# A change to a kernel

A Trainium2 kernel in raw Bass. Each change is traced through the code before it is run; then its result is given, and at the end why.

## The inputs

From the reference program:

~~~python
D_MODEL = 1024
BATCH = 1
SEQ = 512
DEPTH = 2
GRID_W = 64
CTX_LEN = 256
EPS = 1e-6
F_MIN = 1e-6
A_HEAD_DIM = 128
A_HEADS = D_MODEL // (2 * A_HEAD_DIM)
A_WIDTH = A_HEADS * A_HEAD_DIM
HGRN_CHUNK = 64
B_GROUPS = 4
B_WIDTH = D_MODEL - A_WIDTH
B_GROUP_DIM = B_WIDTH // B_GROUPS
B_CHUNK = 128
EV_IN = 5 * A_WIDTH + 2 * B_WIDTH
C_WIDTH = D_MODEL // 4
C_GROUPS = 4
C_GROUP_DIM = C_WIDTH // C_GROUPS
MLA_V_DIM = 128
MLA_HEADS = (D_MODEL - C_WIDTH) // MLA_V_DIM
MLA_NOPE = 128
MLA_ROPE = 64
MLA_QK = MLA_NOPE + MLA_ROPE
Q_LORA = 384
KV_LORA = 256
OD_IN = C_WIDTH + Q_LORA + KV_LORA + MLA_ROPE
ROPE_THETA = 10000.0
ATTN_BLOCK = 128
D_FF = 2816
CONV_W = 3
DEPTH_2 = 1
DN_HEADS = 8
DN_DK = 128
DN_DV = 128
DN_QK_WIDTH = DN_HEADS * DN_DK
DN_WIDTH = DN_HEADS * DN_DV
CONV_K = 4
CHUNK = 64
DIL_CONFIGS = ((128, 1), (512, 4), (2048, 16))
HEADS_PER_GROUP = 4
ATTN_HEADS = HEADS_PER_GROUP * len(DIL_CONFIGS)
ATTN_HEAD_DIM = 64
N_IN = sum(IN_SPLITS)
def setup_inputs(seed=0):
    out = dict(first_inputs(seed))
    for name, value in second_inputs(seed + 1).items():
        if name != "x":
            out[name + "_2"] = value
    return out
def setup_inputs(seed=0):
    import zlib
    import numpy as np
    out = dict(_drawn_inputs(seed))
    spreads = {}
    factors = {'ctx': 6.292,
     'norm_mix_w': 7.522,
     'norm_ffn_w': 6.319,
     'ev_onorm_w': 8.0,
     'ev_vnorm_w': 8.0,
     'ev_bs': 3.466,
     'od_qa_norm_w': 8.0,
     'od_w_qb': 2.769,
     'od_kva_norm_w': 8.0,
     'od_q_norm_w': 8.0,
     'od_k_norm_w': 8.0,
     'ffn_conv_b': 8.0,
     'norm_w_2': 7.359,
     'ada_b_2': 8.0,
     'a_log_2': 2.986,
     'dn_norm_w_2': 8.0,
     'final_norm_w_2': 2.781}
    for name, (base, spread) in spreads.items():
        noise = np.random.default_rng([zlib.crc32(name.encode()), seed]).standard_normal(out[name].shape)
        drawn = base * np.exp(spread * noise) if base else spread * noise
        out[name] = jnp.asarray(drawn.astype(out[name].dtype))
    for name, factor in factors.items():
        out[name] = (out[name] * factor).astype(out[name].dtype)
    return out
~~~

## The kernel

This version passes the check below. Parts that the changes do not touch are left out, as marked.

~~~python
import concourse.bass as bass
from concourse import mybir
from contextlib import ExitStack
F32 = mybir.dt.float32
F32R = mybir.dt.float32r
ALU = mybir.AluOpType
ACT = mybir.ActivationFunctionType
AX = mybir.AxisListType
P = 128
D = 1024
DT = D // P
CTX = 256
# ... lines 13 to 39 left out
    def keep_busy(self, out, n):
        for _ in range(n):
            self.nc.tensor.matmul(out, self.ident[:, :], self.ident[:, :], start=True, stop=True)
    def signals(self, stage, names):
        new = [self.nc.alloc_semaphore(f"{stage}_{n}") for n in names.split()]
        self.current = self.current + new
        return new
# ... lines 47 to 53 left out
def even(n, a, b):
    return [a + (k + 0.5) * (b - a) / n for k in range(n)]
def merged(*times):
    turns = [(at, t) for t, own in enumerate(times) for at in own]
    return [t for _, t in sorted(turns)]
def weave(order, *programs):
    for t in order:
        next(programs[t], None)
    for program_ in programs:
        for _ in program_:
            pass
class Side:
    def __init__(self, K, c, name, w_t, w_first, first, n, rows, scratch, bias, mod, buffers=None):
        nc = self.nc = K.nc
        self.w_t, self.w_first, self.first, self.n = w_t, w_first, first, n
        self.rows, self.scratch, self.bias, self.mod = rows, scratch, bias, mod
        self.vecs = rows.shape[1]
        self.raw, self.sum = buffers if buffers is not None else (
            c.enter_context(nc.sbuf_tensor(f"{name}_side_raw", [P, 2, D], F32)),
            c.enter_context(nc.sbuf_tensor(f"{name}_side_sum", [P, 2, self.vecs], F32)))
        loaded0, loaded1, self.summed, self.biased = K.signals(
            name, "side_loaded0 side_loaded1 side_summed side_biased")
        self.loaded = [loaded0, loaded1]
# ... lines 77 to 104 left out
        self.K, self.hi, self.lo, self.x, self.segs, self.scales, self.waits = K, hi, lo, x, segs, scales, waits
        self.first = []
        at = 0
        for a, b, scale, shift in segs:
# ... lines 109 to 117 left out
        pair, last = self.PAIR, self.first[-1]
# ... lines 119 to 122 left out
        order = [seg[3] for seg in self.segs] if len(self.segs) > 1 else [self.segs[0][3]] * 2
# ... lines 124 to 126 left out
        for wait in self.waits:
            dve.wait_ge(*wait)
        for out, weight, scale in self.scales:
            nc.vector.tensor_scalar(out, scale, 1.0, None, ALU.add).then_inc(self.one_more, 1)
        for n, (out, weight, scale) in enumerate(self.scales):
# ... lines 132 to 143 left out
        for first, (a, b, scale, shift) in zip(self.first, self.segs):
# ... lines 145 to 155 left out
        for first, (a, b, scale, shift) in zip(self.first, self.segs):
# ... lines 157 to 161 left out
    def __init__(self, K, c, name, w, n, kt, rhs_hi, rhs_lo, t0, T, on_act, on_dve, nxt, extra="", side=None,
                 rms_of=None, acc=None, after=None, split_turn=1, parts=1, then=1, ready=None, scaled=None,
                 makes=None, square=None, rms_ps=None):
        nc = K.nc
        self.K, self.name, self.w, self.n, self.kt, self.T, self.t0 = K, name, w, n, kt, T, t0
        self.nxt, self.side, self.rms_of, self.after, self.parts = nxt, side, rms_of, after, parts
# ... lines 168 to 192 left out
        self.slots = (n + 1) * kt
# ... lines 194 to 196 left out
        K.split_ahead = self.then
# ... lines 198 to 235 left out
        K, n = self.K, self.n
# ... lines 237 to 242 left out
        for _ in range(self.slots):
            yield
    def act(self, act):
        K, nc = self.K, self.K.nc
        def split(i):
            if i >= self.n + self.then:
                return
            g, width = self.tile(i)
            act.wait_ge(K.w_loaded[g % 2], 16 * (g // 2 + 1))
            for wait in self.matmuls_done(i - 2):
                act.wait_ge(*wait)
            nc.scalar.activation(K.whi[:, g % 2, 0:width], K.raw[:, g % 2, 0:width], ACT.Copy).then_inc(K.hi_done, 1)
# ... lines 255 to 281 left out
        K, nc = self.K, self.K.nc
        def split(i):
            if i >= self.n + self.then:
                return
            g, width = self.tile(i)
            dve.wait_ge(K.hi_done, g + 1)
            for wait in self.matmuls_done(i - 2):
                dve.wait_ge(*wait)
            nc.vector.tensor_tensor(K.wlo[:, g % 2, 0:width], K.raw[:, g % 2, 0:width],
                                    K.whi[:, g % 2, 0:width].bitcast(F32), ALU.subtract).then_inc(K.lo_done, 1)
# ... lines 292 to 318 left out
        K, nc = self.K, self.K.nc
# ... lines 320 to 375 left out
def product(K, name, w, n, kt, rhs_hi, rhs_lo, t0, T, on_act, on_dve, nxt, extra="", side=None, rms_of=None,
            busy=0):
# ... lines 378 to 400 left out
def copy_out(K, dst, func, others=()):
# ... lines 402 to 414 left out
def model_norm(K, name, x, t0, T, mods, hi=None, lo=None, plain=None, work=None,
               rows=None, given=True):
# ... lines 417 to 424 left out
        squared, total, logged, rooted, scaled, hi_done, rows_in = K.signals(
            name, "squared total logged rooted scaled hi_done rows_in")
# ... lines 427 to 493 left out
        last = g.K.nc.scalar.activation(dst[:, a:b], dst[:, a:b], ACT.Identity, bias=g.K.shift[:, i % 2, v:v + 1])
    last.then_inc(signal, 1)
def times_roots(g, dve, dst, i):
    K, nc = g.K, g.K.nc
# ... lines 498 to 513 left out
        self.K, self.T, self.conv_w, self.conv_b = K, T, conv_w, conv_b
# ... lines 515 to 613 left out
    def act(self, act):
        act.wait_ge(self.up, 1)
        self.nc.scalar.activation(self.lb[:, 1, :], self.lb[:, 0, :], ACT.Exp).then_inc(self.e_done, 1)
    def dve_first(self, dve):
        self.nc.vector.tensor_tensor(self.lb[:, 0, :], self.lb_cols, self.lb_cols, ALU.subtract).then_inc(self.up, 1)
    def dve(self, dve):
        nc, lb = self.nc, self.lb
        dve.wait_ge(self.e_done, 1)
        nc.vector.reciprocal(lb[:, 2, :], lb[:, 1, :]).then_inc(self.p_inv, 1)
        dve.wait_ge(self.p_inv, 1)
        nc.vector.tensor_tensor(lb[:, 2, :], lb[:, 1, :], lb[:, 2, :], ALU.mult).then_inc(self.p_done, 1)
        dve.wait_ge(self.p_done, 1)
        nc.vector.tensor_tensor(lb[:, 3, :], lb[:, 2, :], lb[:, 2, :], ALU.subtract).then_inc(self.lb_done, 1)
        dve.wait_ge(self.lb_done, 1)
        nc.vector.tensor_scalar(lb[:, 4, :], lb[:, 3, :], -1.0, 1.0, ALU.mult, ALU.add).then_inc(self.ready, 1)
# ... lines 629 to 633 left out
        self.K, self.A, self.x, self.cols, self.mod, self.scale = K, A, x, cols, mod, scale
# ... lines 635 to 637 left out
        G = self.GROUPS
# ... lines 639 to 646 left out
        K.split_ahead = 2
    def sp(self, sp):
        K, A = self.K, self.A
# ... lines 650 to 667 left out
        K, nc, x = self.K, self.nc, self.x
# ... lines 669 to 680 left out
        def split(g):
            act.wait_ge(K.w_loaded[g], 16)
            nc.scalar.activation(K.whi[:, g, 0:D], K.raw[:, g, 0:D], ACT.Copy).then_inc(K.hi_done, 1)
# ... lines 684 to 699 left out
        nc.scalar.activation(rstd, rstd, ACT.Exp, scale=-0.5).then_inc(self.rooted, 1)
# ... lines 701 to 711 left out
        K, nc, x, mod = self.K, self.nc, self.x, self.mod
# ... lines 713 to 747 left out
        def split(g):
            dve.wait_ge(K.hi_done, g + 1)
            nc.vector.tensor_tensor(K.wlo[:, g, 0:D], K.raw[:, g, 0:D], K.whi[:, g, 0:D].bitcast(F32),
                                    ALU.subtract).then_inc(K.lo_done, 1)
# ... lines 752 to 762 left out
        K, nc = self.K, self.nc
# ... lines 764 to 808 left out
    H = A_HEADS
# ... lines 810 to 818 left out
        scaled, floored, turned, v_back = K.signals("pj", "scaled floored turned v_back")
# ... lines 820 to 840 left out
        flow = Flow(K, c, "qvz", w, 4 * H, DT, h_hi, h_lo, 0, TOK, [(0, take)], [(1, forget)], nxt, side=side,
                    acc=acc, ready=[[(start.lo_done, k + 1)] for k in range(DT)])
# ... lines 843 to 864 left out
        order = merged(even(flow.slots, 0, flow.slots),
                       even(2 * n_chunks, (2 * H + 1) * DT, (4 * H - 1) * DT))
# ... lines 867 to 891 left out
        self.K, self.q, self.v, self.z, self.masks_in = K, q, v, z, masks_in
        H = A_HEADS
        self.NL = NL = len(JOINED)
        self.W = W = H * CHUNK
        self.steps, self.first = TOK // CHUNK, CTX // CHUNK
# ... lines 897 to 903 left out
        self.k, self.S, self.state = ([taken(f"{n}{d}", 1, work)[:, 0, :] for d in range(2)]
                                      for n in ("k", "S", "state"))
        self.kt = taken("kt", 1, work)[:, 0, :]
        self.eb_end = [c.enter_context(nc.sbuf_tensor(f"gl_eb_end{d}", [P, H], F32)) for d in range(2)]
        bank = [c.enter_context(nc.psum_tensor(f"gl_bank{m}", [P, 512], F32)) for m in range(4)]
# ... lines 909 to 950 left out
        nc, H, NL, W = self.nc, A_HEADS, self.NL, self.W
# ... lines 952 to 962 left out
        def sums(n):
            d = n % 2
            dve.wait_ge(self.logged, n + 1)
            for h in range(H):
                order = slice(None, None, -1) if d else slice(None)
                b = self.of_z(n)[:, h, order]
                last = nc.vector.tensor_tensor_scan(b, self.K.ones[:, :], b, 0.0, ALU.mult, ALU.add)
            last.then_inc(self.summed, 1)
# ... lines 971 to 1059 left out
        nc, NL = self.nc, self.NL
# ... lines 1061 to 1090 left out
        nc, H, NL = self.nc, A_HEADS, self.NL
# ... lines 1092 to 1151 left out
    TURNS = 12
    def __init__(self, K, c, ws_in, bs_in, weights, out, work, taken):
        nc = self.nc = K.nc
        self.K, self.out, self.weights, self.ws_in, self.bs_in = K, out, weights, ws_in, bs_in
# ... lines 1156 to 1180 left out
        at, _, width = f.banks[part]
# ... lines 1182 to 1196 left out
        nc, K, H = self.nc, self.K, self.HALF
# ... lines 1198 to 1225 left out
        nc, K, H = self.nc, self.K, self.HALF
# ... lines 1227 to 1267 left out
    def dve(self, dve):
        nc, H = self.nc, self.HALF
        for g in range(B_GROUPS):
            for _ in range(6):
                yield
            dve.wait_ge(self.rooted, g + 1)
            nc.vector.scalar_tensor_tensor(out=self.gb[g % 2], in0=self.gb[g % 2], scalar=self.weights[:, g:g + 1],
                                           in1=self.roots, op0=ALU.mult, op1=ALU.mult).then_inc(self.normed, 1)
            for _ in range(6):
                yield
def recurrence_and_mix(K, A, h_hi, h_lo, q, v, z, y_mlp, weights, x, nxt):
    nc = K.nc
    with ExitStack() as c:
# ... lines 1281 to 1293 left out
        flow = Flow(K, c, "uv", A["ev_uv"], 2 * B_GROUPS, DT, h_hi, h_lo, 0, TOK,
                    [(0, cm.gelus)], [(2, cm.gate)],
                    nxt, acc=[c.enter_context(nc.psum_tensor(f"uv_acc{j}", [P, 512], F32)) for j in range(3)], parts=2)
# ... lines 1297 to 1301 left out
        order = merged(flow_times, gl.times(0, 8, 14.3), mix_times)
# ... lines 1303 to 1318 left out
    TURNS = 8
    def __init__(self, K, c, o, g, weights, y_mlp, hi, lo):
        nc = self.nc = K.nc
        self.K, self.o, self.g, self.weights, self.y_mlp, self.hi, self.lo = K, o, g, weights, y_mlp, hi, lo
# ... lines 1323 to 1328 left out
        nc, H, o = self.nc, A_HEADS, self.o
# ... lines 1330 to 1349 left out
        nc, H, o = self.nc, A_HEADS, self.o
# ... lines 1351 to 1373 left out
    def pe(self, pe):
        nc, H = self.nc, A_HEADS
        for h in range(H):
            yield
            if h >= 2:
                pe.wait_ge(self.logged, h - 1)
            self.K.keep_busy(self.ps[h % 2][:, 0:P], (0, 8, 5, 3)[h])
            pe.wait_ge(self.squared, h + 1)
            for col, width in ((256, 256), (512, 512)):
                last = nc.tensor.matmul(self.ps[h % 2][:, col:col + width], self.K.ones[:, :],
                                        self.sq[:, h % 2, col - 256:col - 256 + width], start=True, stop=True)
            last.then_inc(self.total, 1)
            for _ in range(self.TURNS - 1):
                yield
def layer0(K, nc, A, x, x_back, col, cols, mods, mod0, scale1, y_hi, y_lo):
    E = Arena(nc, "st")
# ... lines 1390 to 1392 left out
    with ExitStack() as even_:
        def ev(n, shape, dt=F32, where=even_):
            return where.enter_context(nc.sbuf_tensor("ev_" + n, shape, dt))
        H = A_HEADS
# ... lines 1397 to 1449 left out
    raw, sums = E.at("side_raw", E.ROWS + 12 * D, [P, 2, D]), E.at("side_sum", E.ROWS + 20 * D, [P, 2, 2])
    K.shift = E.at("shift", E.ROWS + 20 * D + 32, [P, 2, 2])
# ... lines 1452 to 1458 left out
        rows_in, rows_done = K.signals("f0", "rows_in rows_done")
# ... lines 1460 to 1494 left out
        order = merged(*times, even(9, begin2 - 2 * t8l + 4, begin2 + 2 * t8))
# ... lines 1496 to 1544 left out
def program(nc, A, out, taps):
    with ExitStack() as ctx:
        K = Core(nc, ctx)
        K.ident = K.keep("ident", [P, P])
        K.ones = K.keep("ones", [P, P])
        K.ones64 = K.keep("ones64", [P, P])
        K.eps = K.keep("eps", [P, 1])
# ... lines 1552 to 1563 left out
        E = Arena(nc, "mid")
# ... lines 1565 to 1705 left out
    def act(self, act):
        nc, NT = self.nc, self.NT
        for m in range(2 * NT):
            yield
            act.wait_ge(self.by_channel, m + 1)
            nc.scalar.activation(self.chan[:, m, :], self.ps_c[:, 0:2 * P],
                                 ACT.Copy).then_inc(self.taken, 1)
        for f in range(2):
            for _ in range(NT):
                yield
            act.wait_ge(self.done, f + 1)
            nc.scalar.activation(self.hi[:, f, :], self.ps_y[:, :], ACT.Copy).then_inc(self.hi_done, 1)
        yield
        yield
    def dve(self, dve):
        for _ in range(3 * self.NT):
            yield
        for f in range(2):
            dve.wait_ge(self.hi_done, f + 1)
            self.nc.vector.tensor_tensor(self.lo[:, f, :], self.ps_y[:, :], self.hi[:, f, :].bitcast(F32),
                                         ALU.subtract).then_inc(self.lo_done, 1)
            for _ in range(self.NT if f == 0 else 2):
                yield
# ... lines 1729 to 1742 left out
    def pe(self, pe):
        pe.wait_ge(self.loaded, 32)
        for i, (tile, waits) in enumerate(self.jobs):
            for wait in waits:
                pe.wait_ge(*wait)
            if i:
                pe.wait_ge(self.by_sin, i)
            self.nc.tensor.matmul(self.ps[:, :], self.sw[:, :], tile, start=True, stop=True).then_inc(self.swapped, 1)
            for _ in range(self.TURNS):
                yield
    def dve(self, dve):
        nc = self.nc
        for i, (tile, waits) in enumerate(self.jobs):
            yield
            if i:
                dve.wait_ge(self.done, i)
            dve.wait_ge(self.swapped, i + 1)
            nc.vector.tensor_tensor(self.other[:, :], self.ps[:, :], self.tab[:, 1, :], ALU.mult).then_inc(self.by_sin, 1)
            nc.vector.tensor_tensor(tile, tile, self.tab[:, 0, :], ALU.mult).then_inc(self.by_cos, 1)
            yield
            dve.wait_ge(self.by_sin, i + 1)
            dve.wait_ge(self.by_cos, i + 1)
            nc.vector.tensor_tensor(tile, tile, self.other[:, :], ALU.add).then_inc(self.done, 1)
            yield
# ... lines 1767 to 1804 left out
class LatentAttention:
# ... lines 1806 to 1812 left out
        def sb(n, shape):
            return c.enter_context(nc.sbuf_tensor("la_" + n, shape, F32))
# ... lines 1815 to 1862 left out
    def dve(self, dve):
# ... lines 1864 to 1880 left out
        def lower(h):
# ... lines 1882 to 1919 left out
def layer1(K, nc, A, x, col, mods, scale2, od, y_hi, y_lo):
    with ExitStack() as odd:
        def sb(n, shape, dt=F32, where=odd):
            return where.enter_context(nc.sbuf_tensor("od_s_" + n, shape, dt))
# ... lines 1924 to 1933 left out
        with ExitStack() as c:
# ... lines 1935 to 1940 left out
            def keys(act, f, i, part):
# ... lines 1942 to 2012 left out
def late(K, nc, A, x, col, mods, scale2, mod2, y_hi, y_lo):
    E = Arena(nc, "late")
    pairs, rows = E.at("pairs", 0, [P, 3, LAT]), E.at("rows", 12 * LAT, [P, 1, D])
    raw, scratch = E.at("side_raw", 12 * LAT + 4 * D, [P, 2, D]), E.at("scratch", 12 * LAT + 12 * D, [P, D])
    sums = E.at("side_sum", 12 * LAT + 16 * D, [P, 2, 1])
# ... lines 2018 to 2023 left out
    with ExitStack() as c:
# ... lines 2025 to 2028 left out
        rows_in, rows_done = K.signals("f1", "rows_in rows_done")
# ... lines 2030 to 2066 left out
def layout1(np, I, A, blocks):
# ... lines 2068 to 2080 left out
    A["dft_c"] = np.concatenate([np.kron(np.eye(2), np.cos(a)), np.kron(np.eye(2), np.sin(a))],
                                axis=1).astype(np.float32)
# ... lines 2083 to 2096 left out
DN_HEADS = 8
NG = 2
GH = DN_HEADS // NG
DN_SCALE = float(P) ** -0.5
class NormPieces:
# ... lines 2102 to 2107 left out
    def act(self, act):
        for k in range(DT):
            act.wait_ge(self.scaled, k + 1)
            self.nc.scalar.activation(self.hi[:, k, :], self.work[:, k, :], ACT.Identity,
                                      bias=self.shift[:, k:k + 1]).then_inc(self.hi_done, 1)
    def dve(self, dve):
        nc = self.nc
        def lower(k):
# ... lines 2116 to 2129 left out
class Projections:
    def __init__(self, K, c, w, h_hi, h_lo, ab, dst, taps_w, a_log, dt_bias, by_token, nxt, ready):
# ... lines 2132 to 2134 left out
        def sb(n, shape):
            return c.enter_context(nc.sbuf_tensor("dq_" + n, shape, F32))
# ... lines 2137 to 2153 left out
    def take(self, act, f, i):
# ... lines 2155 to 2293 left out
def delta_projections(K, norm, w, h_hi, h_lo, ab, dst, taps_w, a_log, dt_bias, by_token, nxt):
    with ExitStack() as c:
        p = Projections(K, c, w, h_hi, h_lo, ab, dst, taps_w, a_log, dt_bias, by_token, nxt, norm.waits())
# ... lines 2297 to 2317 left out
class Fills:
    def __init__(self, full, empty, per_turn, emptied_per_turn=None):
        self.full, self.empty = full, empty
        self.per_turn, self.emptied = per_turn, emptied_per_turn or per_turn
    def wait_full(self, eng, turn, k):
        eng.wait_ge(self.full, turn * self.per_turn + k)
    def wait_empty(self, eng, turn, k):
        eng.wait_ge(self.empty, turn * self.emptied + k)
JOINS = (2, 4, 8, 16, 32, 64, 128)
def delta_rule(K, qkv, by_token, consts, join_masks, spare, cst, make_flow):
    nc = K.nc
    H, W, NL = DN_HEADS, GH * P, len(JOINS)
    TURNS = LAT // CHUNK
# ... lines 2331 to 2337 stand in the diff
        low, attn, grow, lowt, part, X, XT, kend, state = S
# ... lines 2339 to 2361 stand in the diff
            return colv.unsqueeze(2).to_broadcast([P, GH, P])
        def over_heads(m):
            return m.unsqueeze(1).to_broadcast([P, GH, P])
        def src(part_, G, s):
            return qkv[:, part_ * H + G * GH:part_ * H + (G + 1) * GH, s * CHUNK:(s + 1) * CHUNK]
        def one(part_, G, s, h):
            return qkv[:, part_ * H + G * GH + h, s * CHUNK:(s + 1) * CHUNK]
        def decay(G, s):
            return by_token[:, s, G * GH:(G + 1) * GH]
        def beta(G, s):
            return by_token[:, s, H + G * GH:H + (G + 1) * GH]
        def hc(h):
            return slice(h * P, (h + 1) * P)
        def in_order(begin, product_in, change, finish):
            def half(G, s, between):
                for n in range(1, NL):
                    product_in(G, s, n)
                    yield
                    for piece, o, so in between[2 * n - 2:2 * n - 1]:
                        piece(o, so)
                    yield
                    change(G, s, n)
# ... lines 2384 to 2407 stand in the diff
                sp.dma_start(cst, consts).then_inc(loaded, 16)
                sp.dma_start(joins[:, :, :], join_masks).then_inc(loaded, 16)
# ... lines 2410 to 2425 stand in the diff
                    nc.scalar.activation(attn[G][:, :], bank[G][1][:, :], ACT.Exp).then_inc(B[G].empty, 1)
                    Dk[G].wait_full(act, s, 1)
                    nc.scalar.activation(grow[G][:, :], bank[G][3][:, :], ACT.Exp).then_inc(Dk[G].empty, 1)
                def lower(G, s):
                    C[G].wait_full(act, s, 2)
# ... lines 2431 to 2447 stand in the diff
                    nc.vector.memset(state[G][:, :], 0.0).then_inc(turn_done[G], 1)
                dve.wait_ge(loaded, 32)
                def columns(G, s):
                    dve.wait_ge(turn_done[G], s + 1)
# ... lines 2452 to 2466 stand in the diff
                    C[G].wait_full(dve, s, 1)
                    nc.vector.tensor_tensor(low[G][:, :], low[G][:, :], bank[G][2][:, :],
                                            ALU.mult).then_inc(C[G].empty, 1)
                    C[G].wait_empty(dve, s, 1)
                    nc.vector.tensor_tensor(v3(low[G][:, :]), v3(low[G][:, :]), per_head(beta(G, s)),
                                            ALU.mult).then_inc(low2[G], 1)
                def queries(G, s):
                    dve.wait_ge(mask_q[G], s + 1)
                    Dk[G].wait_full(dve, s, 2)
                    nc.vector.tensor_tensor(attn[G][:, :], attn[G][:, :], bank[G][3][:, :],
                                            ALU.mult).then_inc(Dk[G].empty, 1)
                    Dk[G].wait_empty(dve, s, 1)
# ... lines 2479 to 2489 stand in the diff
                    nc.vector.tensor_tensor(src(2, G, s), v3(bank[G][3][:, :]), per_head(beta(G, s)),
                                            ALU.mult).then_inc(Dk[G].empty, 1)
# ... lines 2492 to 2523 stand in the diff
                    else:
# ... lines 2525 to 2530 stand in the diff
                                            ALU.mult).then_inc(C[G].empty, 1)
# ... lines 2532 to 2546 stand in the diff
                    last.then_inc(then, 1)
                def turn_over(out, t, then):
# ... lines 2549 to 2561 stand in the diff
                    each_head(bank[G][1], lambda h: g_after[G][:, h, :], lambda h: upto, B[G].full)
                    if G == 1 and s == 0:
# ... lines 2564 to 2570 stand in the diff
                    each_head(bank[G][3], lambda h: one(1, G, s, h), lambda h: one(0, G, s, h), Dk[G].full)
                def lower(G, s):
                    pe.wait_ge(low2[G], s + 1)
                    C[G].wait_empty(pe, s, 1)
                    turn_over(bank[G][2], lambda h: low[G][:, hc(h)], C[G].full)
                def keys(G, s):
                    Dk[G].wait_empty(pe, s, 2)
                    turn_over(bank[G][3], lambda h: one(1, G, s, h), Dk[G].full)
# ... lines 2579 to 2617 stand in the diff
                    elif s < TURNS - 1:
                        Dk[0].wait_empty(pe, s + 1, 4)
                    else:
                        pe.wait_ge(turn_done[0], TURNS + 1)
                    for h in range(GH):
                        nc.tensor.matmul(bank[G][2][:, hc(h)], state[G][:, hc(h)], grow[G][:, hc(h)], start=True,
                                         stop=False)
                        last = nc.tensor.matmul(bank[G][2][:, hc(h)], one(2, G, s, h), attn[G][:, hc(h)],
# ... lines 2626 to 2633 stand in the diff
        nc = self.nc = K.nc
        self.K, self.g, self.qkv, self.mask, self.o, self.lse = K, g, qkv, mask, out, lse
        self.NB = NB = LAT // P
        self.WB = 2 * P if g == 0 else P
        self.WS = WS = NB * self.WB
        self.slots = 2 * self.TURNS
        def sb(n, shape):
            return c.enter_context(nc.sbuf_tensor(f"da{g}_{n}", shape, F32))
        self.msk = sb("msk", [P, WS])
        self.qs, self.ks, self.vs, self.vt = (sb(n, [P, LAT]) for n in ("qs", "ks", "vs", "vt"))
        self.p, self.pt = sb("p", [P, 2, WS]), sb("pt", [P, 2, WS])
# ... lines 2645 to 2756 left out
    def pe(self, pe):
        nc, K, g, NB, WB = self.nc, self.K, self.g, self.NB, self.WB
        ident = K.ident[:, :]
        def block_of(t, b):
            return t[:, b * P:(b + 1) * P]
        for u in range(2):
# ... lines 2763 to 2771 left out
            for b in range(NB):
                first = b if g else max(b - 1, 0)
# ... lines 2774 to 2808 left out
            for b in range(NB):
                for r in range(2):
                    last = nc.tensor.matmul(self.ps_l[64 * r:64 * r + 64, b * P:(b + 1) * P], self.lrow[:, r, b, :],
                                            ident, start=True, stop=True)
# ... lines 2813 to 2900 left out
class NormedReadout:
# ... lines 2902 to 2912 left out
    def sums(self, i):
        return self.ps[:, (i % 6) * LAT:(i % 6 + 1) * LAT]
# ... lines 2915 to 2958 left out
    def dve(self, dve):
# ... lines 2960 to 2973 left out
        def lower(m):
# ... lines 2975 to 2989 left out
def second(K, nc, A, out, x, col, mods, scale1):
    with ExitStack() as body:
        def sb(n, shape, dt=F32, where=body):
            return where.enter_context(nc.sbuf_tensor("s2_" + n, shape, dt))
        E = Arena(nc, "s2")
# ... lines 2995 to 3005 left out
        with ExitStack() as dn:
            by_token = sb("by_token", [P, LAT // CHUNK, 2 * DN_HEADS], F32, dn)
# ... lines 3008 to 3039 left out
        with ExitStack() as at:
# ... lines 3041 to 3050 left out
            sig = sb("sig", [P, 2, LAT], F32, at)
# ... lines 3052 to 3077 left out
            def lower(dve, g, i):
# ... lines 3079 to 3082 left out
            with ExitStack() as c:
# ... lines 3084 to 3091 left out
                g3 = Flow(K, c, "pgb", A["gate_b"], DT, DT, h_hi, h_lo, 0, LAT, [(0, sigmoid), (2, upper)],
                          [(0, gate_b), (2, lower)], (A["w_out2"], DT), "used summed_up in_upper in_lower", acc=acc,
                          after=g2, then=2)
# ... lines 3095 to 3126 left out
def layout2(np, I, A, blocks):
# ... lines 3128 to 3136 left out
    for g in range(3):
        A[f"da{g}"] = blocks(at[:, 0:3, g].reshape(D, 768))
    A["da_z"] = blocks(at[:, 3].reshape(D, 768))
    A["gate_a"] = blocks(w[:, 7184:8208])
    A["gate_b"] = blocks(w[:, 8208:9232])
    A["proj_a"] = blocks(I["w_proj_a_2"][0])
    A["proj_b"] = blocks(I["w_proj_b_2"][0])
    A["w_out2"] = blocks(I["w_out_2"][0])
# ... lines 3145 to 3151 stand in the diff
    none = np.full((P, P), off)
    A["da_mask0"] = np.concatenate([m for b in range(4) for m in ((before if b else none), own)],
                                   axis=1).astype(np.float32)
    cls = np.where((r >= t) & (r % 4 == t % 4), 0, off)
    A["da_mask12"] = np.stack([np.tile(own, 4), np.tile(cls, 4)]).astype(np.float32)
def layout0(np, A):
    qg, vz = A["ev_qg"], A["ev_vz"]
    half = A_HEADS * P
# ... lines 3160 to 3259 left out
~~~

## The check

Each version is built for the chip and then run in the instruction-level simulator with its race detector on. The run must end, and the outputs must be finite and agree with the reference within bounds. A version can fail by a data race, a semaphore race, a deadlock, NaN or inf, wrong values, a read of memory that it has not written, or a refusal by the build. The simulator fills memory that was never written with NaN and refuses most reads of bytes that still belong to an earlier tile. The race detector takes semaphore waits and drains, with what follows from them, as order. Queue order serves between TensorE's matmuls and transposes, except in the row-tile case below; on another engine it does not order a compute instruction's write after an earlier compute instruction's read, whatever the distance. It also counts as data races, when nothing orders them, two engines on one PSUM bank and 32-partition quadrant, reads included; two matmuls from different row tiles of one tiling mode into one bank and quadrant; and two Pool instructions in which different Q7 cores both read or both write the same 16 partitions, the cores being counted from each operand's start partition. A wait on an engine's compute instruction covers its earlier compute instructions. Most reads of SBUF or PSUM bytes last written under another tensor's name are refused, padding included.

## Change 1, to the kernel above

~~~diff
--- before.py
+++ after.py
@@ -2331,7 +2331,7 @@
     with ExitStack() as c:
         def sb(n, shape):
             return c.enter_context(nc.sbuf_tensor("dr_" + n, shape, F32))
-        joins = sb("joins", [P, NL + 1, P])
+        joins = sb("joins", [P, NL, P])
         upto, after, upto_scaled = cst[:, 0, :], cst[:, 1, :], cst[:, 2, :]
         S = [[sb(f"{n}{G}", [P, W]) for G in range(NG)] for n in
              ("low", "attn", "grow", "lowt", "part", "x", "xt", "kend", "state")]
@@ -2339,23 +2339,25 @@
         XL = low
         g_rows = [spare[:, 0:GH, G * P:(G + 1) * P] for G in range(NG)]
         g_after = [spare[:, GH:2 * GH, G * P:(G + 1) * P] for G in range(NG)]
-        ecol = [sb(f"ecol{G}", [P, 3, GH]) for G in range(NG)]
-        bcol = [sb(f"bcol{G}", [P, GH]) for G in range(NG)]
+        ecol = sb("ecol", [P, 3, TURNS, H])
+        bcol = sb("bcol", [P, TURNS, H])
         shared = c.enter_context(nc.psum_tensor("dr_bank3", [P, 512], F32))
         bank = [[c.enter_context(nc.psum_tensor(f"dr_bank{n}{G}", [P, 512], F32)) for n in range(3)] + [shared]
                 for G in range(NG)]
         flow = make_flow(c, [c.enter_context(nc.psum_tensor("dr_acc", [P, LAT], F32))])
-        each = ("turn_done rows_in after_in bcol_done low1 low2 low3 xt1 x_first xt_first "
-                "part_done mask_q kb_done qd_done fullA emptyA fullB emptyB fullC emptyC fullD emptyD").split()
-        made = K.signals("dr", "loaded " + " ".join(f"{n}{G}" for G in range(NG) for n in each))
-        loaded = made[0]
-        sig = [made[1 + G * len(each):1 + (G + 1) * len(each)] for G in range(NG)]
-        (turn_done, rows_in, after_in, bcol_done, low1, low2, low3, xt1, x_first,
-         xt_first, part_done, mask_q, kb_done, qd_done) = [[sig[G][m] for G in range(NG)] for m in range(14)]
-        A = [Fills(sig[G][14], sig[G][15], NL + 2) for G in range(NG)]
-        B = [Fills(sig[G][16], sig[G][17], NL) for G in range(NG)]
-        C = [Fills(sig[G][18], sig[G][19], NL + 2) for G in range(NG)]
-        Dk = [Fills(sig[G][20], sig[G][21], 5, 4) for G in range(NG)]
+        each = ("turn_done rows_in after_in low1 low2 xt1 xt_first x_turned "
+                "part_done mask_q qd_done fullA emptyA fullB emptyB fullC emptyC fullD emptyD").split()
+        made = K.signals("dr", "loaded sums_done ecol_done bcol_done " +
+                         " ".join(f"{n}{G}" for G in range(NG) for n in each))
+        loaded, sums_done, ecol_done, bcol_done = made[0:4]
+        sig = [made[4 + G * len(each):4 + (G + 1) * len(each)] for G in range(NG)]
+        (turn_done, rows_in, after_in, low1, low2, xt1, xt_first, x_turned,
+         part_done, mask_q, qd_done) = [[sig[G][m] for G in range(NG)] for m in range(11)]
+        A = [Fills(sig[G][11], sig[G][12], NL + 1) for G in range(NG)]
+        B = [Fills(sig[G][13], sig[G][14], 3) for G in range(NG)]
+        C = [Fills(sig[G][15], sig[G][16], NL + 2) for G in range(NG)]
+        Dk = [Fills(sig[G][17], sig[G][18], 5, 4) for G in range(NG)]
+        TURNED = 5
         def v3(t):
             return t.rearrange("p (h t) -> p h t", h=GH)
         def per_head(colv):
@@ -2384,24 +2386,29 @@
                     yield
                     for piece, o, so in between[2 * n - 1:2 * n]:
                         piece(o, so)
-                    yield
+                    yield "changed"
             def ended(G, s):
                 return [(piece, G, s) for piece in finish]
             def begun(G, s):
                 return [(piece, G, s) for piece in begin]
             for piece in begin:
                 piece(0, 0)
-                yield
+                yield "begun"
             for s in range(TURNS):
                 yield from half(0, s, ([] if s == 0 else ended(1, s - 1)) + begun(1, s))
                 yield from half(1, s, ended(0, s) + ([] if s == TURNS - 1 else begun(0, s + 1)))
             for piece in finish:
                 piece(1, TURNS - 1)
-                yield
+                yield "finished"
         def nothing(G, s):
             pass
-        turns = sum(1 for _ in in_order([nothing] * 8, lambda G, s, n: None, lambda G, s, n: None, [nothing] * 3))
-        order = merged(even(turns, 0, turns), even(flow.slots, 0, turns))
+        turns = list(in_order([nothing] * 8, lambda G, s, n: None, lambda G, s, n: None, [nothing] * 2))
+        changed = [t for t, what in enumerate(turns) if what == "changed"]
+        first, last = 10, 8 + flow.kt
+        spread = flow.slots - first - last
+        slots = (even(first, -2, 8) + [changed[m * len(changed) // spread] + 0.9 for m in range(spread)]
+                 + even(last, len(turns) - 2.2, len(turns)))
+        order = merged(even(len(turns), 0, len(turns)), slots)
         with K.block() as block:
             @block.sync
             def _(sp):
@@ -2410,16 +2417,17 @@
                 weave([], flow.sp(sp))
             @block.scalar
             def _(act):
-                act.wait_ge(loaded, 32)
+                def all_decays(G, s):
+                    act.wait_ge(sums_done, 1)
+                    nc.scalar.activation(ecol[:, :, :, :].rearrange("p a s h -> p (a s h)"),
+                                         bank[0][0][:, 0:3 * TURNS * H], ACT.Exp).then_inc(ecol_done, 1)
                 def copies(G, s):
                     act.wait_ge(turn_done[G], s + 1)
                     nc.scalar.activation(g_rows[G], per_head(decay(G, s)), ACT.Copy).then_inc(rows_in[G], 1)
-                def column_decays(G, s):
+                    if G == 0 and s == 0:
+                        all_decays(G, s)
+                def decays_low(G, s):
                     A[G].wait_full(act, s, 1)
-                    nc.scalar.activation(ecol[G][:, :, :], bank[G][0][:, 0:3 * GH].rearrange("p (a h) -> p a h", a=3),
-                                         ACT.Exp).then_inc(A[G].empty, 1)
-                def decays_low(G, s):
-                    A[G].wait_full(act, s, 2)
                     nc.scalar.activation(low[G][:, :], bank[G][0][:, :], ACT.Exp).then_inc(A[G].empty, 1)
                 def decays(G, s):
                     B[G].wait_full(act, s, 1)
@@ -2431,17 +2439,12 @@
                     nc.scalar.activation(lowt[G][:, :], bank[G][2][:, :], ACT.Copy).then_inc(C[G].empty, 1)
                 def product_in(G, s, n):
                     A[G].wait_full(act, s, 2 + n)
-                    if n == 1:
-                        act.wait_ge(x_first[G], s + 1)
                     nc.scalar.activation(XL[G][:, :], bank[G][0][:, :], ACT.Copy).then_inc(A[G].empty, 1)
-                def w_out(G, s):
-                    A[G].wait_full(act, s, NL + 2)
-                    nc.scalar.activation(src(1, G, s), v3(bank[G][0][:, :]), ACT.Copy, scale=-1.0).then_inc(A[G].empty, 1)
                 def values_out(G, s):
-                    B[G].wait_full(act, s, NL)
+                    B[G].wait_full(act, s, 3)
                     nc.scalar.activation(src(2, G, s), v3(bank[G][1][:, :]), ACT.Copy).then_inc(B[G].empty, 1)
-                weave(order, in_order([copies, column_decays, decays, decays_low, lower, nothing, nothing, nothing],
-                                      product_in, lambda G, s, n: None, [w_out, values_out, nothing]), flow.act(act))
+                weave(order, in_order([copies, nothing, decays, decays_low, lower, nothing, nothing, nothing],
+                                      product_in, lambda G, s, n: None, [values_out, nothing]), flow.act(act))
             @block.vector
             def _(dve):
                 for G in range(NG):
@@ -2452,15 +2455,17 @@
                     nc.vector.tensor_tensor(g_after[G], over_heads(after), per_head(decay(G, s)),
                                             ALU.mult).then_inc(after_in[G], 1)
                 def beta_decayed(G, s):
-                    A[G].wait_empty(dve, s, 1)
-                    nc.vector.tensor_tensor(bcol[G][:, :], beta(G, s), ecol[G][:, 0, :],
-                                            ALU.mult).then_inc(bcol_done[G], 1)
+                    if G == 0 and s == 0:
+                        dve.wait_ge(ecol_done, 1)
+                        nc.vector.scalar_tensor_tensor(out=bcol[:, :, :], in0=by_token[:, :, H:2 * H], scalar=-1.0,
+                                                       in1=ecol[:, 0, :, :], op0=ALU.mult,
+                                                       op1=ALU.mult).then_inc(bcol_done, 1)
                 def mask_attn(G, s):
                     B[G].wait_empty(dve, s, 1)
                     nc.vector.tensor_tensor(v3(attn[G][:, :]), v3(attn[G][:, :]), over_heads(upto_scaled),
                                             ALU.mult).then_inc(mask_q[G], 1)
                 def mask_low(G, s):
-                    A[G].wait_empty(dve, s, 2)
+                    A[G].wait_empty(dve, s, 1)
                     nc.vector.tensor_tensor(v3(low[G][:, :]), v3(low[G][:, :]), over_heads(after),
                                             ALU.mult).then_inc(low1[G], 1)
                     dve.wait_ge(low1[G], s + 1)
@@ -2479,11 +2484,9 @@
                     nc.vector.scalar_tensor_tensor(out=v3(grow[G][:, :]), in0=src(0, G, s), scalar=DN_SCALE,
                                                    in1=v3(grow[G][:, :]), op0=ALU.mult, op1=ALU.mult).then_inc(qd_done[G], 1)
                 def keys(G, s):
-                    dve.wait_ge(bcol_done[G], s + 1)
                     Dk[G].wait_full(dve, s, 3)
-                    nc.vector.tensor_tensor(src(1, G, s), v3(bank[G][3][:, :]), per_head(bcol[G][:, :]),
-                                            ALU.mult).then_inc(kb_done[G], 1)
-                    nc.vector.tensor_tensor(v3(kend[G][:, :]), v3(bank[G][3][:, :]), per_head(ecol[G][:, 1, :]),
+                    nc.vector.tensor_tensor(v3(kend[G][:, :]), v3(bank[G][3][:, :]),
+                                            per_head(ecol[:, 1, s, G * GH:(G + 1) * GH]),
                                             ALU.mult).then_inc(Dk[G].empty, 1)
                 def values(G, s):
                     Dk[G].wait_full(dve, s, 4)
@@ -2492,32 +2495,31 @@
                 def part_of(G, n):
                     nc.vector.tensor_tensor(v3(part[G][:, :]), v3(lowt[G][:, :]), over_heads(joins[:, n, :]),
                                             ALU.mult).then_inc(part_done[G], 1)
+                def turned(G):
+                    nc.vector.transpose(X[G][:, :], XT[G][:, :]).then_inc(x_turned[G], 1)
                 def single_tokens(G, s):
-                    dve.wait_ge(low2[G], s + 1)
-                    nc.vector.tensor_tensor(v3(X[G][:, :]), v3(low[G][:, :]), over_heads(joins[:, NL, :]),
-                                            ALU.mult).then_inc(low3[G], 1)
                     C[G].wait_empty(dve, s, 2)
                     nc.vector.tensor_tensor(v3(XT[G][:, :]), v3(lowt[G][:, :]), over_heads(joins[:, 0, :]),
                                             ALU.mult).then_inc(xt1[G], 1)
                     part_of(G, 1)
-                    dve.wait_ge(low3[G], s + 1)
-                    nc.vector.tensor_tensor(v3(X[G][:, :]), over_heads(K.ident[:, :]), v3(X[G][:, :]),
-                                            ALU.subtract).then_inc(x_first[G], 1)
                     dve.wait_ge(xt1[G], s + 1)
                     nc.vector.tensor_tensor(v3(XT[G][:, :]), over_heads(K.ident[:, :]), v3(XT[G][:, :]),
                                             ALU.subtract).then_inc(xt_first[G], 1)
+                    dve.wait_ge(xt_first[G], s + 1)
+                    turned(G)
+                    if G == 0 and s == 0:
+                        dve.wait_ge(bcol_done, 1)
+                    A[G].wait_full(dve, s, 2)
+                    Dk[G].wait_empty(dve, s, 4)
+                    for h in range(GH):
+                        last = nc.vector.scalar_tensor_tensor(
+                            out=one(2, G, s, h), in0=bank[G][0][:, hc(h)],
+                            scalar=bcol[:, s, G * GH + h:G * GH + h + 1], in1=one(2, G, s, h), op0=ALU.mult, op1=ALU.add)
+                    last.then_inc(A[G].empty, 1)
                 def change(G, s, n):
                     if n < NL - 1:
                         A[G].wait_full(dve, s, 2 + n)
                         part_of(G, n + 1)
-                        B[G].wait_full(dve, s, n + 1)
-                        C[G].wait_full(dve, s, n + 2)
-                        if n == 1:
-                            dve.wait_ge(x_first[G], s + 1)
-                        else:
-                            B[G].wait_empty(dve, s, n)
-                        nc.vector.tensor_tensor(X[G][:, :], X[G][:, :], bank[G][1][:, :],
-                                                ALU.subtract).then_inc(B[G].empty, 1)
                     C[G].wait_full(dve, s, n + 2)
                     if n == 1:
                         dve.wait_ge(xt_first[G], s + 1)
@@ -2525,6 +2527,14 @@
                         C[G].wait_empty(dve, s, n + 1)
                     nc.vector.tensor_tensor(XT[G][:, :], XT[G][:, :], bank[G][2][:, :],
                                             ALU.subtract).then_inc(C[G].empty, 1)
+                    if n < TURNED:
+                        C[G].wait_empty(dve, s, n + 2)
+                        turned(G)
+                    elif n == TURNED:
+                        dve.wait_ge(x_turned[G], (s + 1) * TURNED)
+                        B[G].wait_full(dve, s, 2)
+                        nc.vector.tensor_tensor(X[G][:, :], X[G][:, :], bank[G][1][:, :],
+                                                ALU.subtract).then_inc(B[G].empty, 1)
                 def take(G, s):
                     C[G].wait_full(dve, s, NL + 2)
                     nc.vector.tensor_scalar(src(0, G, s), v3(bank[G][2][:, :]), 1.0, None,
@@ -2532,15 +2542,14 @@
                     Dk[G].wait_full(dve, s, 5)
                     for h in range(GH):
                         last = nc.vector.scalar_tensor_tensor(
-                            out=state[G][:, hc(h)], in0=state[G][:, hc(h)], scalar=ecol[G][:, 2, h:h + 1],
+                            out=state[G][:, hc(h)], in0=state[G][:, hc(h)],
+                            scalar=ecol[:, 2, s, G * GH + h:G * GH + h + 1],
                             in1=bank[G][3][:, hc(h)], op0=ALU.mult, op1=ALU.add)
                     last.then_inc(turn_done[G], 1)
                 weave(order, in_order([columns, beta_decayed, mask_attn, mask_low, queries, keys, values, single_tokens],
-                                      lambda G, s, n: None, change, [nothing, nothing, take]), flow.dve(dve))
+                                      lambda G, s, n: None, change, [nothing, take]), flow.dve(dve))
             @block.tensor
             def _(pe):
-                K.keep_busy(bank[1][2][:, 0:P], 10)
-                pe.wait_ge(loaded, 32)
                 def each_head(out, lhsT, rhs, then):
                     for h in range(GH):
                         last = nc.tensor.matmul(out[:, hc(h)], lhsT(h), rhs(h), start=True, stop=True)
@@ -2549,13 +2558,17 @@
                     for h in range(GH):
                         last = nc.tensor.transpose(out[:, hc(h)], t(h), K.ident[:, :])
                     last.then_inc(then, 1)
-                def sums(G, s):
+                def all_sums():
+                    pe.wait_ge(loaded, 32)
+                    for m, left in enumerate((upto, after, K.ones[:, :])):
+                        last = nc.tensor.matmul(bank[0][0][:, m * TURNS * H:(m + 1) * TURNS * H], left,
+                                                by_token[:, :, 0:H], start=True, stop=True)
+                    last.then_inc(sums_done, 1)
+                def key_products(G, s):
                     pe.wait_ge(turn_done[G], s + 1)
-                    for m, left in enumerate((upto, after, K.ones[:, :])):
-                        last = nc.tensor.matmul(bank[G][0][:, m * GH:(m + 1) * GH], left, decay(G, s),
-                                                start=True, stop=True)
-                    last.then_inc(A[G].full, 1)
                     each_head(bank[G][2], lambda h: one(1, G, s, h), lambda h: one(1, G, s, h), C[G].full)
+                    if G == 0 and s == 0:
+                        all_sums()
                 def decays(G, s):
                     pe.wait_ge(rows_in[G], s + 1)
                     pe.wait_ge(after_in[G], s + 1)
@@ -2564,7 +2577,8 @@
                         Dk[0].wait_empty(pe, 0, 4)
                     each_head(bank[G][3], lambda h: g_rows[G][:, h, :], lambda h: upto, Dk[G].full)
                 def decays_low(G, s):
-                    A[G].wait_empty(pe, s, 1)
+                    if G == 0 and s == 0:
+                        pe.wait_ge(ecol_done, 1)
                     each_head(bank[G][0], lambda h: upto, lambda h: g_after[G][:, h, :], A[G].full)
                 def queries(G, s):
                     Dk[G].wait_empty(pe, s, 1)
@@ -2579,39 +2593,31 @@
                 def values(G, s):
                     Dk[G].wait_empty(pe, s, 3)
                     turn_over(bank[G][3], lambda h: one(2, G, s, h), Dk[G].full)
+                def old_state(G, s):
+                    A[G].wait_empty(pe, s, 1)
+                    each_head(bank[G][0], lambda h: one(1, G, s, h), lambda h: state[G][:, hc(h)], A[G].full)
                 def product_in(G, s, n):
                     pe.wait_ge(part_done[G], (NL - 1) * s + n)
-                    if n == 1:
-                        pe.wait_ge(x_first[G], s + 1)
-                        pe.wait_ge(xt_first[G], s + 1)
+                    if n <= TURNED:
+                        pe.wait_ge(x_turned[G], TURNED * s + n)
                     else:
-                        B[G].wait_empty(pe, s, n)
-                        C[G].wait_empty(pe, s, n + 1)
+                        B[G].wait_empty(pe, s, 2)
                     A[G].wait_empty(pe, s, n + 1)
                     each_head(bank[G][0], lambda h: part[G][:, hc(h)], lambda h: X[G][:, hc(h)], A[G].full)
                 def change(G, s, n):
                     A[G].wait_empty(pe, s, n + 2)
-                    if n == 1:
+                    C[G].wait_empty(pe, s, n + 1)
+                    each_head(bank[G][2], lambda h: XL[G][:, hc(h)], lambda h: XT[G][:, hc(h)], C[G].full)
+                    if n == TURNED:
                         B[G].wait_empty(pe, s, 1)
-                        C[G].wait_empty(pe, s, 2)
-                    if n < NL - 1:
                         each_head(bank[G][1], lambda h: XT[G][:, hc(h)], lambda h: XL[G][:, hc(h)], B[G].full)
-                    each_head(bank[G][2], lambda h: XL[G][:, hc(h)], lambda h: XT[G][:, hc(h)], C[G].full)
-                def w(G, s):
+                def new_values(G, s):
                     C[G].wait_empty(pe, s, NL + 1)
-                    pe.wait_ge(kb_done[G], s + 1)
-                    each_head(bank[G][0], lambda h: one(1, G, s, h), lambda h: XT[G][:, hc(h)], A[G].full)
-                def new_values(G, s):
-                    A[G].wait_empty(pe, s, NL + 2)
-                    Dk[G].wait_empty(pe, s, 4)
-                    for h in range(GH):
-                        nc.tensor.matmul(bank[G][1][:, hc(h)], XT[G][:, hc(h)], one(2, G, s, h), start=True,
-                                         stop=False)
-                        last = nc.tensor.matmul(bank[G][1][:, hc(h)], one(1, G, s, h), state[G][:, hc(h)],
-                                                start=False, stop=True)
-                    last.then_inc(B[G].full, 1)
+                    B[G].wait_empty(pe, s, 2)
+                    A[G].wait_empty(pe, s, 2)
+                    each_head(bank[G][1], lambda h: XT[G][:, hc(h)], lambda h: one(2, G, s, h), B[G].full)
                 def read_out(G, s):
-                    B[G].wait_empty(pe, s, NL)
+                    B[G].wait_empty(pe, s, 3)
                     pe.wait_ge(qd_done[G], s + 1)
                     if G == 0:
                         Dk[1].wait_empty(pe, s, 4)
@@ -2626,8 +2632,8 @@
                                                 start=False, stop=True)
                     last.then_inc(C[G].full, 1)
                     each_head(bank[G][3], lambda h: kend[G][:, hc(h)], lambda h: one(2, G, s, h), Dk[G].full)
-                weave(order, in_order([sums, decays, decays_low, queries, lower, keys, values, nothing], product_in,
-                                      change, [w, new_values, read_out]), flow.pe(pe))
+                weave(order, in_order([key_products, decays, decays_low, queries, lower, keys, values, old_state], product_in,
+                                      change, [new_values, read_out]), flow.pe(pe))
 class Dilated:
     TURNS = 10
     def __init__(self, K, c, g, qkv, mask, out, lse):
@@ -3145,7 +3151,7 @@
     r, t = np.arange(P)[:, None], np.arange(P)[None, :]
     A["dr_consts"] = np.stack([r <= t, r > t, (r <= t) * DN_SCALE], axis=1).astype(np.float32)
     joins = [(r // n == t // n) & (r % n < n // 2) & (t % n >= n // 2) for n in JOINS]
-    A["dr_joins"] = np.stack(joins + [joins[0].T], axis=1).astype(np.float32)
+    A["dr_joins"] = np.stack(joins, axis=1).astype(np.float32)
     off = np.float32(-1e30)
     own = np.where(r >= t, 0, off)
     before = np.where(t >= r, 0, off)
~~~

### Trace

1. Inventory, in the diff's order.
 - `joins` shrinks to `[P, NL, P]`.
 - `ecol`/`bcol` become single tensors over all turns and heads. Signals are re-listed: `low3`, `x_first`, `kb_done` go; `sums_done`, `ecol_done`, `x_turned` come; `bcol_done` becomes a single signal. A has 8 fills per turn, B 3, C 9, Dk 5/4. `TURNED = 5`.
 - `in_order` yields labels, two finishing pieces remain, and `order` is rebuilt from labelled turns.
 - ACT: the `loaded` wait goes, `all_decays` reads `bank[0][0]` once, and `w_out` and the per-turn column decays go.
 - DVE: one-time `bcol`; `keys` loses its write of `src(1)`; `turned` transposes XT into X; `single_tokens` folds `old_state` into the values; `change` touches X only at n = 5.
 - PE: `all_sums` and `old_state` come, `w` goes, `change` issues bank 2 before bank 1, `new_values` is one product.
 - `dr_joins` loses its last plane.

2. Shapes of joins. `JOINS` has 7 entries, so NL = 7, and the host stack has 7 planes. The remaining reads are `joins[:, 0, :]` and `joins[:, n, :]` with n up to 6. The DMA shape agrees and no plane 7 is read. The tensor loses 512 bytes a partition, while ecol and bcol grow by small amounts, so space is not an issue.

3. One-time sums. Does anything read `by_token` or `ecol` early? PE: `key_products` waits on turn_done, then `all_sums` waits `loaded, 32`, does three matmuls into `bank[0][0]`, and increments sums_done. ACT waits `sums_done, 1` and writes all of ecol. DVE waits `ecol_done, 1` before bcol. `decays_low(0,0)` has `pe.wait_ge(ecol_done, 1)` before reusing `bank[0][0]`. DVE reads of ecol in `keys` follow that DVE wait in program order. ACT's dropped `loaded` wait protected nothing it still reads: `copies` uses by_token only, which this block does not load. PE's later uses of `upto` follow `all_sums` on the same queue, and `all_sums` comes before `decays`. The link is complete.

4. A counts, per turn: `decays_low` fills 1, `old_state` fills 2, `product_in` n = 1..6 fills 3..8. Empties: ACT 1, DVE 2 in `single_tokens`, ACT 3..8. That is 8 each, matching NL + 1. `product_in` n waits for n+1 empties: n = 1 waits 2, n = 6 waits 7. For s ≥ 1 `decays_low` no longer waits on A, but `change(6)` waited `A.wait_empty(s, 8)` earlier on PE. The bank is therefore free.

5. B counts: `decays` 1, `change(5)` 2, `new_values` 3; the empties come from ACT, DVE, ACT. `read_out` waits 3, so the next turn's `decays` finds the bank drained. C: `key_products` 1, `lower` 2, `change` n gives n+2 (3..8), `read_out` 9. Dk keeps its four empties per turn. No count is unreachable, and `product_in(5)` waits x_turned 5s+5, produced after `change(4)` on DVE, so no cycle appears.

6. Is the vector transpose sound? The Trainium skill's VectorE page says the DVE transposes independent 32×32 blocks, not a full 128×128. `turned` runs after xt_first (joins of 2) and after `change` n = 1..4 (joins of 4, 8, 16, 32). Up to there XT is block diagonal with blocks of at most 32, so blockwise transposition equals the full one. At n = 5 (64) the code switches to `X - bank1`. Both operands are fp32 SBUF. The value argument holds.

7. Order around `turned`. X is read by PE's `product_in(n)`; `turned` at n follows `C.wait_full(dve, s, n + 2)`, which `change(n)`'s bank-2 matmuls increment after `product_in(n)` on PE. A wait on a compute instruction covers that engine's earlier compute instructions. The XT write preceding it has `C.wait_empty(dve, s, n + 2)`. For the first one, `xt_first` is waited. At the start of a turn X's earlier readers lie behind waits on later PE fills. Closed.

8. `single_tokens` adds `bank[G][0]` times bcol into the values. A full 2 orders `old_state`; `Dk[G].wait_empty(dve, s, 4)` orders DVE's own earlier write of src(2). State is settled by PE's turn_done wait. bcol carries −1, so the result is beta·v − beta·decay·(k·state), as the old w path gave. PE's `new_values` waits `A.wait_empty(pe, s, 2)` before reading src(2). Sound.

9. XL is `low`. ACT's `product_in(1)` lost its `x_first` wait, which guarded DVE's read of low in the old `single_tokens`; that read is gone too. The remaining reader, PE's `lower`, precedes the `product_in` fill on PE. Closed.

10. `change` at n = 5 on PE, in issue order:
 - `each_head(bank[G][2], XL, XT, C[G].full)`, four matmuls, the last bringing C.full to 9s + 7;
 - `B[G].wait_empty(pe, s, 1)`, already met by ACT's `decays`;
 - `each_head(bank[G][1], lambda h: XT[G][:, hc(h)], XL, B[G].full)`, four matmuls that read XT as the stationary operand, the last bringing B.full to 3s + 2.

 The removed lines had bank 1 first, so C.full covered it. Does DVE now wait for the bank-1 matmuls before writing XT?

11. DVE at n = 5: A full 7, `part_of(G, 6)`, then `C[G].wait_full(dve, s, n + 2)`, that is 9s + 7, then `C.wait_empty` 6 (DVE's own n = 4 write), then `tensor_tensor(XT, XT, bank2, subtract)`. Only afterwards, in the `elif`, comes `B[G].wait_full(dve, s, 2)`. So the write of XT needs only the bank-2 matmuls, while the bank-1 matmuls, issued after them, read XT.

 With s = 0, G = 0: C.full reaches 7, DVE may begin overwriting `XT[0]` while PE is still to read head 0 to head 3. B full 2 protects X alone. The same holds for every G and turn.

12. Could another edge order it? DVE's waits on PE before that write are A full 7 and C full 7, both signalled by earlier PE instructions. PE's wait between the groups is on B.empty from ACT's `decays`, which comes earlier and does not order the read before DVE's write. The Flow matmuls woven in sit between pieces, not inside this one. Nothing orders the read before the write. The values may also be mixed, since bank 1 would see updated XT.

13. At n = 6, PE waits `B.wait_empty(pe, s, 2)`, which follows the XT write on DVE; `change` issues the bank-1 matmuls only at n = 5, so only n = 5 is exposed.

14. Weighing: the counts balance, so a hang is unlikely, and no operand looks illegal. The unordered read of XT by the bank-1 matmuls against DVE's XT update at n = 5 is present on every schedule, and a race detector should meet it in the first turn, ahead of any comparison of values. The forecast is a data race on `xt`.

Verdict before the run: it fails with a data race (chance of passing: 4 in 100).

### Result

The version failed with a data race.

~~~text
RaceCondition: Single-core race (core 0)
WRITE(dr_xt0) without proper synchronization with prior op READ(dr_xt0) which is PE instruction #10360, but this WRITE is only synchronized with PE instructions through #10359.
Prior Instruction I-19721 :  PE Matmult wait:S[dr_emptyB0]>=1 out=[dt.float32@dr_bank10_set:[[512, 128], [1, 128]]] in=[dt.float32@dr_low0_set:[[512, 128], [1, 128]], dt.float32@dr_xt0_set:[[512, 128], [1, 128]]] start_tensor_calc=True stop_tensor_calc=True tile_size=(128, 128) tile_position=(0, 0) 
Current Instruction I-18960 : DVE TensorTensor wait:S[dr_emptyC0]>=6 out=[dt.float32@dr_xt0_set:[[512, 128], [1, 512]]] in=[dt.float32@dr_xt0_set:[[512, 128], [1, 512]], dt.float32@dr_bank20_set:[[512, 128], [1, 512]]] op=AluOpType.subtract  update:S[dr_emptyC0]++1
~~~

## Trying a fix

Steps 10 and 11 found it. PE #10360, I-19721, is the first bank-1 matmul of `change` at n = 5, waiting `dr_emptyB0` >= 1. I-18960 is DVE's subtract into `dr_xt0`, waiting `dr_emptyC0` >= 6; its PE order ends at #10359, the last bank-2 matmul.

~~~diff
--- before.py
+++ after.py
@@ -2608,8 +2608,8 @@
                     A[G].wait_empty(pe, s, n + 2)
                     C[G].wait_empty(pe, s, n + 1)
-                    each_head(bank[G][2], lambda h: XL[G][:, hc(h)], lambda h: XT[G][:, hc(h)], C[G].full)
                     if n == TURNED:
                         B[G].wait_empty(pe, s, 1)
                         each_head(bank[G][1], lambda h: XT[G][:, hc(h)], lambda h: XL[G][:, hc(h)], B[G].full)
+                    each_head(bank[G][2], lambda h: XL[G][:, hc(h)], lambda h: XT[G][:, hc(h)], C[G].full)
                 def new_values(G, s):
                     C[G].wait_empty(pe, s, NL + 1)
~~~

With bank 1 issued first, the C full that DVE awaits before writing XT also covers the bank-1 reads. Both groups still follow the A and C empty waits, so XL and XT are ready. B empty 1 comes from ACT's earlier `decays`, so no cycle or count changes. The main risk is a fault that the race hid, in the rewritten values path, the blockwise transpose or the new slot order; the recount shows none. Chance of passing: 87 in 100.

The patched version passed the check.

The run confirms that issuing bank 1 first at n = 5 removes the race and shows no second fault; the patched version was not run on a chip. It cures the fault: C full now covers the bank-1 reads of XT. Moving the X update with `B[G].wait_full(dve, s, 2)` ahead of the XT write is another place to mend.

## Why change 1 failed

The deciding rule is the check's own: a wait on an engine's compute instruction covers its earlier compute instructions, and none issued later. Before the change two things protected XT: `change` on PE issued bank 1 ahead of bank 2, so the C full covered both groups, and DVE waited for B full and updated X before it wrote XT.

A chip is exposed too: the Trainium skill's architecture page says that engines synchronise only through semaphores and calls unsynced access to one memory a real hazard. Whether a given run would come out wrong was not run.

The trace in hindsight. Steps 10 and 11 decided it, and both hold. One clause of step 1 is false: `change` touches X not only at n = 5, since at n = 1 to 4 it rewrites X through `turned(G)`, as steps 6 and 7 have it; the finding does not rest on it. The patched version passes with the other changed parts unaltered, which in the simulator supports the count, transpose and one-time-sum steps. Step 3 touches left-out lines, but the finding does not depend on them.

To carry over. When matmul groups that share an operand are reordered, check that each engine overwriting that operand waits, directly or through a chain of waits, on a signal raised by the last matmul that reads it or by a later compute instruction or drain of that engine. A signal fired by an earlier group on the same queue does not cover that read.
